# A change to a kernel

A Trainium2 kernel in raw Bass. Each change is traced through the code before it is run; then its result is given, and at the end why.

## The inputs

From the reference program:

~~~python
D_MODEL = 2048
BATCH = 1
SEQ = 256
DEPTH = 1
ATTN_HEADS = 8
HEAD_DIM = 128
ATTN_WIDTH = ATTN_HEADS * HEAD_DIM
CONV_WIDTH = D_MODEL // 2
CONV_K = 3
MOBA_BLOCK = 256
MOBA_TOP_K = 3
QUERY_CHUNK = 64
D_FF = 4 * D_MODEL
PLE_DIM = 256
RMS_EPS = 1e-6
IN_SIZES = (ATTN_WIDTH, ATTN_WIDTH, ATTN_WIDTH, CONV_WIDTH, CONV_WIDTH, CONV_WIDTH, D_MODEL, D_MODEL)
IN_COLS = sum(IN_SIZES)
N_MIXERS = 2
N_META = 16
CONV_WIDTH_2 = 31
HEAD_DIM_2 = 64
N_HEADS = D_MODEL // HEAD_DIM_2
N_KV_HEADS = N_HEADS // 8
GROUP = N_HEADS // N_KV_HEADS
WINDOW = 128
BLOCK = 128
N_BUCKETS = 32
MAX_DISTANCE = 128
D_FF_2 = ((8 * D_MODEL + 3 * 256 - 1) // (3 * 256)) * 256
QKV_WIDTH = (N_HEADS + 2 * N_KV_HEADS) * HEAD_DIM_2
LN_EPS = 1e-5
NEG_INF = -1e30
_drawn_inputs = setup_inputs
def setup_inputs(seed=0):
    out = dict(first_inputs(seed))
    for name, value in second_inputs(seed + 1).items():
        if name != "x":
            out[name + "_2"] = value
    return out
def setup_inputs(seed=0):
    import zlib
    import numpy as np
    out = dict(_drawn_inputs(seed))
    spreads = {}
    factors = {'g_q': 8.0,
     'g_k': 8.0,
     'g_ple': 8.0,
     'conv_b_in_2': 4.461,
     'conv_b_dw_2': 2.784,
     'conv_ln_g_2': 4.317,
     'conv_ln_b_2': 4.998,
     'conv_b_out_2': 3.063,
     'norm_mix_pre_2': 4.579,
     'norm_mix_post_2': 5.173,
     'norm_ffn_pre_2': 4.368,
     'norm_ffn_post_2': 6.367}
    for name, (base, spread) in spreads.items():
        noise = np.random.default_rng([zlib.crc32(name.encode()), seed]).standard_normal(out[name].shape)
        drawn = base * np.exp(spread * noise) if base else spread * noise
        out[name] = jnp.asarray(drawn.astype(out[name].dtype))
    for name, factor in factors.items():
        out[name] = (out[name] * factor).astype(out[name].dtype)
    return out
~~~

## The kernel

This version passes the check below. Parts that the changes do not touch are left out, as marked.

~~~python
from contextlib import ExitStack
import concourse.bass as bass
from concourse import mybir
F32 = mybir.dt.float32
F32R = mybir.dt.float32r
ALU = mybir.AluOpType
ACT = mybir.ActivationFunctionType
AX_X = mybir.AxisListType.X
ds = bass.ds
P = 128
D = 2048
T = 256
KT = D // P
HEADS, HD = 8, 128
# ... lines 15 to 18 left out
META = 16
TM = T + META
TAPS2 = 31
# ... lines 22 to 40 left out
    at, hp, unit = {}, 0, 0
    for name, n, per in sizes:
# ... lines 43 to 46 left out
def two_block_kernel(nc, io, out):
    at, _, UNITS = plan()
    with ExitStack() as ctx:
        def sb(name, shape, dt=F32, where=ctx):
            return where.enter_context(nc.sbuf_tensor(name, shape, dt))
        def sem(name):
            return ctx.enter_context(nc.semaphore(name))
        r = sb("r", [P, KT, T])
        A = sb("A", [P, KT, 2 * TM], F32R)
        B = sb("B", [P, KT, 2 * T], F32R)
# ... lines 57 to 59 left out
        work = sb("work", [P, 12804])
# ... lines 61 to 67 left out
        ident = sb("ident", [P, P])
        ones_r = sb("ones_r", [P, P], F32R)
        three = sb("three", [P, 1])
        gv = sb("gv", [P, 2, P])
        taps2 = sb("taps2", [P, KT, TAPS2])
# ... lines 73 to 75 left out
            S = sb("S", [P, 3 * P], F32, early)
# ... lines 77 to 81 left out
        gp = ctx.enter_context(nc.psum_tensor("gp", [P, 4, 512], F32))
        xp = ctx.enter_context(nc.psum_tensor("xp", [P, 4, 512], F32))
        ones = ones_r[:].bitcast(F32)
        sq_parts = B[:, KT - 2:KT, :]
        def part(M, which, i, n):
            a = which * (TM if M is A else T)
            return M[:, i:i + n, a:a + T] if isinstance(i, int) else M[:, ds(i, n), a:a + T]
        def both_parts(M, kt):
            return M[:, kt, :].rearrange("p (a t) -> p a t", a=2)[:, :, 0:T]
        def area(a, n, w):
            return work[:, a:a + n * w].rearrange("p (n w) -> p n w", n=n)
        qkv = work[:, 0:24 * T].rearrange("p (a h t) -> p a h t", a=3, h=HEADS)
        qkv_flat = area(0, 24, T)
        GA = area(24 * T, KT, T)
        cr = area(40 * T, CT, T)
        cin = area(48 * T, 2, T + 2)
        GC = area(0, KT, T)
# ... lines 99 to 110 stand in the diff
        F = area(0, KT, T)
        ot = work[:, KT * T:3 * KT * T].rearrange("p (a d) -> p a d", a=2)
        vec = {}
        for row, name in enumerate(["g_mix", "g_mlp", "g_ple"]):
            vec[name] = (0, 16 * row)
        vec["b_in"], vec["b_dw"], vec["ln_g"], vec["ln_b"] = (0, 48), (0, 80), (0, 96), (0, 112)
        for row, name in enumerate(["b_out", "mix_pre", "mix_post", "ffn_pre", "ffn_post"]):
            vec[name] = (1, 16 * row)
        vec["g_q"], vec["g_k"], vec["w_conv"] = (1, 80), (1, 81), (1, 82)
        def col(name, i):
            half, c = vec[name]
            return gv[:, half, ds(c + i, 1)]
        loaded = [sem(f"loaded{i}") for i in range(RING)]
        hi_ready, lo_ready, unit_used = sem("hi_ready"), sem("lo_ready"), sem("unit_used")
        cross_out, evacuated = sem("cross_out"), sem("evacuated")
        x_loaded = [sem(f"x_loaded{i}") for i in range(4)]
        v_loaded, late_loaded, gain_loaded = sem("v_loaded"), sem("late_loaded"), sem("gain_loaded")
        consts, consts0 = sem("consts"), sem("consts0")
        x_turned, x_hi, h1_ready = sem("x_turned"), sem("x_hi"), sem("h1_ready")
        vec_turned, vec_ready = sem("vec_turned"), sem("vec_ready")
        acc_ready, squared = sem("acc_ready"), sem("squared")
        stat_ready, var_ready, root_ready = sem("stat_ready"), sem("var_ready"), sem("root_ready")
        inverse_ready = sem("inverse_ready")
        newton, rstd_ready = sem("newton"), sem("rstd_ready")
        r_updated, r_hi, r_ready = sem("r_updated"), sem("r_hi"), sem("r_ready")
        qk_sq, qk_sum, qk_var, qk_ln, qk_root = sem("qk_sq"), sem("qk_sum"), sem("qk_var"), sem("qk_ln"), sem("qk_root")
        qk_newton, qk_rstd, qk_hat, vh_ready = sem("qk_newton"), sem("qk_rstd"), sem("qk_hat"), sem("vh_ready")
        scored, masked, maxed, neg_max, expd = sem("scored"), sem("masked"), sem("maxed"), sem("neg_max"), sem("expd")
        inv_sum, probs, turned, pt_copied = sem("inv_sum"), sem("probs"), sem("turned"), sem("pt_copied")
        pv_done, attn_hi, attn_ready = sem("pv_done"), sem("attn_hi"), sem("attn_ready")
        qkv_ready, ga_ready, gc_ready = sem("qkv_ready"), sem("ga_ready"), sem("gc_ready")
        cc_normed, cin_ready, cr_step = sem("cc_normed"), sem("cin_ready"), sem("cr_step")
        cb_normed, cb_mul, cb_hi, conv1_ready = sem("cb_normed"), sem("cb_mul"), sem("cb_hi"), sem("conv1_ready")
        ga_sig, ga_y, gc_sig, gc_y = sem("ga_sig"), sem("ga_y"), sem("gc_sig"), sem("gc_y")
# ... lines 145 to 150 stand in the diff
        c2_normed, c2_sig, c2_ready, c2_pad = sem("c2_normed"), sem("c2_sig"), sem("c2_ready"), sem("c2_pad")
        tap_done, v_ready = sem("tap_done"), sem("v_ready")
        ln_sq, ln_summed = sem("ln_sq"), sem("ln_summed")
        mean_ready, centred, ln_normed, ln_silu, ln_hi, ln_ready = (sem("mean_ready"), sem("centred"), sem("ln_normed"),
                                                                    sem("ln_silu"), sem("ln_hi"), sem("ln_ready"))
        post_normed, post_sq, out_last = sem("post_normed"), sem("post_sq"), sem("out_last")
        glu_normed, glu_sig, glu_mul, glu_hi, glu_ready = (sem("glu_normed"), sem("glu_sig"), sem("glu_mul"),
                                                           sem("glu_hi"), sem("glu_ready"))
        out_ready, out_turned, stored = sem("out_ready"), sem("out_turned"), sem("stored")
        out_copied = [sem("out_copied0"), sem("out_copied1")]
        def tiles(w):
            return w.rearrange("o (k p) n -> p (o k) n", p=P)
        W = {n: tiles(io[n]) for n in ("w_in", "w_attn_out", "w_conv_out", "w_o", "w_up", "w_down", "w_ple_gate",
# ... lines 164 to 167 left out
        def _(sp):
# ... lines 169 to 176 left out
            def panels(phase, w, its, col0, first_it=0, row0=0):
                n0 = at[phase][1]
                with sp.Fori(first_it, its) as it:
                    for j in range(2):
                        panel(n0 + 8 * it + 4 * j, 0, w, row0, KT, col0 + (2 * it + j) * HPW)
            def pairs(phase, wa, ca, wb, cb, its):
                n0 = at[phase][1]
                with sp.Fori(0, its) as it:
                    panel(n0 + 8 * it, 0, wa, 0, KT, ca + it * HPW)
                    panel(n0 + 8 * it + 4, 0, wb, 0, KT, cb + it * HPW)
# ... lines 187 to 192 left out
            xv = io["x"].rearrange("b (a p) d -> p (b a) d", p=P)
# ... lines 194 to 205 left out
            sp.dma_start(p_raw, io["p"].rearrange("a b (k p) d -> p (a b k) d", p=P)).then_inc(late_loaded, 16)
            sp.wait_ge(vh_ready, HEADS)
            sp.dma_start(meta_raw, io["meta_tokens_2"]).then_inc(late_loaded, 16)
# ... lines 209 to 235 left out
        def _(pe):
            def step(hp, j, n0, M, kt0=0, units=4, slot0=0, ready=None, after=None, meta=False):
                for u in range(units):
# ... lines 239 to 244 left out
                    for k in range(4):
                        kt = kt0 + 4 * u + k
                        first, last = u == 0 and k == 0, u == units - 1 and k == 3
                        for m in range(2):
                            c = k * HPW + m * P
                            hi, lo = whi[:, slot, c:c + P], wlo[:, slot, c:c + P]
                            bank = gp[:, 2 * j + m, :]
                            if meta:
                                o = bank[:, 0:TM]
                                nc.tensor.matmul(o, hi, M[:, kt, 0:TM], start=first, stop=False)
                                nc.tensor.matmul(o, hi, M[:, kt, TM:2 * TM], start=False, stop=False)
                                done = nc.tensor.matmul(o, lo, M[:, kt, 0:TM], start=False, stop=last)
                            else:
                                nc.tensor.matmul(bank.rearrange("p (a t) -> p a t", a=2), hi, both_parts(M, kt),
                                                 start=first, stop=False)
                                done = nc.tensor.matmul(bank[:, T:2 * T], lo, M[:, kt, 0:T], start=False, stop=last)
                    done.then_inc(unit_used, 1)
# ... lines 262 to 264 left out
            def body(phase, it, M, ready, hooks=None, kt0=0, meta=False):
                hp0, n0 = at[phase]
                for j in range(2):
                    after = {u - 4 * j: f for u, f in (hooks or {}).items() if u // 4 == j}
                    step(hp0 + 2 * it + j, j, n0 + 8 * it + 4 * j, M, kt0, ready=ready, after=after, meta=meta)
            def column_sums(k):
                pe.wait_ge(acc_ready, 9 * (k + 1))
                nc.tensor.matmul(xp[:, 0, 0:T], ones, acc[:, 0:T], start=True, stop=False)
                nc.tensor.matmul(xp[:, 0, 0:T], ones, acc[:, T:2 * T], start=False, stop=True).then_inc(stat_ready, 1)
            pe.wait_ge(consts, 4)
            for c in range(4):
# ... lines 276 to 279 left out
                for kk in range(4):
                    for t in range(2):
                        kt = 4 * c + kk
                        o = (kk % 2) * T + t * P
                        done = nc.tensor.transpose(gp[:, 2 * j + kk // 2, o:o + P], xt[:, t, kt * P:kt * P + P], ident[:])
                done.then_inc(x_turned, 1)
# ... lines 286 to 299 stand in the diff
                def f():
                    pe.wait_ge(qk_sq, 3 * h + 3)
                    if past(h):
# ... lines 303 to 309 stand in the diff
                    if past(h):
# ... lines 311 to 345 stand in the diff
            for phase, kt0, ready in (("attn_out", 0, (attn_ready, HEADS, 0)), ("conv_out", CT, (conv1_ready, 0, 2))):
                hp0, n0 = at[phase]
                with pe.Fori(0, 2) as it:
                    for j in range(4):
                        step(hp0 + 4 * it + j, j % 2, n0 + 8 * it + 2 * j, B, kt0, 2, 2 * (j % 2), ready)
            pe.wait_ge(late_loaded, 32)
            for k in range(2):
                for t in range(2):
                    nc.tensor.transpose(xp[:, 1, k * T + t * P:k * T + t * P + P], p_raw[:, t, k * P:k * P + P], ident[:])
            for k in range(KT):
                done = nc.tensor.transpose(xp[:, 2, k * META:(k + 1) * META], meta_raw[:, k * P:k * P + P],
                                           ident[0:META, 0:META])
# ... lines 358 to 367 stand in the diff
                pe.wait_ge(lo_ready, n0 + u + 1)
                for j in range(2):
                    pe.wait_ge(evacuated, XSLOTS + hp0 + 2 * u + j - 1)
                    for k in range(2):
                        for m in range(2):
# ... lines 373 to 375 left out
                            done = nc.tensor.matmul(gp[:, 2 * j + m, T:2 * T], wlo[:, u, c:c + P], pT[:, k, 0:T],
                                                    start=False, stop=(k == 1))
                    done.then_inc([ple_half, unit_used][j], 1)
            column_sums(1)
            with pe.Fori(0, 4) as rnd:
                for phase, M, ready in (("up0", B, (r_ready, 0, 4)), ("down0", A, (hidden_ready, 8 * rnd, 2))):
# ... lines 382 to 389 left out
            def conv2(it, after=None):
                hp0, n0 = at["conv2"]
                for j in range(2):
                    step(hp0 + 2 * it + j, j, n0 + 8 * it + 4 * j, A, ready=(r_ready, 32, 4), meta=True,
# ... lines 394 to 398 left out
            for h in range(8):
                pe.wait_ge(v_ready, h + 1)
                for m in range(2):
                    done = nc.tensor.matmul(xp[:, 0, 0:T], ones, V[:, 2 * h + m, :], start=(h + m == 0), stop=(h + m == 8))
            done.then_inc(stat_ready, 1)
            for h in range(8):
                pe.wait_ge(ln_sq, h + 1)
                for m in range(2):
                    done = nc.tensor.matmul(xp[:, 1, 0:T], ones, [sq, acc][h % 2][:, m * T:m * T + T],
                                            start=(h + m == 0), stop=(h + m == 8))
                done.then_inc(ln_summed if h < 7 else stat_ready, 1)
# ... lines 410 to 412 left out
            body("glu0", 0, A, (r_ready, 48, 4), {6: [lambda: column_sums(5)]})
# ... lines 414 to 430 left out
            for c in range(4):
# ... lines 432 to 434 left out
                for t in range(2):
                    for kk in range(4):
                        bank = (gp if c < 2 else xp)[:, 2 * (c % 2) + t, kk * P:kk * P + P]
                        done = nc.tensor.transpose(bank, r[:, 4 * c + kk, t * P:t * P + P], ident[:])
                done.then_inc(out_turned, 1)
        @block.scalar
        def _(act):
            def take_hi(n, q, slot):
                act.wait_ge(loaded[slot], 16 * q + 16)
                if not isinstance(n, int) or n >= RING:
                    act.wait_ge(unit_used, n - RING + 1)
                nc.scalar.activation(whi[:, slot, :], stage[:, slot, :], ACT.Copy).then_inc(hi_ready, 1)
            def convert(n0, q0, units=4, slot0=0):
                for u in range(units):
                    if not isinstance(n0, int) or n0 + u + RING < UNITS:
                        take_hi(n0 + u + RING, q0 + 1 + (slot0 + u) // RING, (slot0 + u) % RING)
            def take_cross(hp, j, units_done, waited=None, bias=None):
                act.wait_ge(*(waited or (unit_used, units_done)))
                act.wait_ge(evacuated, XSLOTS + hp)
                if bias is None:
                    nc.scalar.activation(cross[:], gp[:, 2 * j:2 * j + 2, T:2 * T], ACT.Copy).then_inc(cross_out, 1)
# ... lines 456 to 459 left out
            def body(phase, it, tail, units=None):
                hp0, n0 = at[phase]
                for j in range(2):
                    n = n0 + 8 * it + 4 * j
                    for u in range(4):
                        take_hi(n + RING + u, n0 // RING + 2 * it + j + 1, u)
                        if units and 4 * j + u in units:
                            for f in units[4 * j + u]:
                                f()
                    take_cross(hp0 + 2 * it + j, j, n + 4)
                    tail(it, j)
            def none(it, j):
                pass
# ... lines 473 to 489 stand in the diff
            for c in range(4):
                act.wait_ge(x_turned, c + 1)
                j = c % 2
                nc.scalar.activation(r[:, 4 * c:4 * c + 4, :].rearrange("p (a b) t -> p a (b t)", a=2),
                                     gp[:, 2 * j:2 * j + 2, :], ACT.Copy).then_inc(evacuated, 1)
                act.wait_ge(evacuated, c + 1)
# ... lines 496 to 505 stand in the diff
                def roots():
                    act.wait_ge(qk_var, h + 1)
                    if past(h):
                        act.wait_ge(qk_hat, 2 * h)
# ... lines 510 to 564 stand in the diff
                hp0, n0 = at[phase]
                with act.Fori(0, 2) as it:
                    for j in range(4):
                        n = n0 + 8 * it + 2 * j
                        convert(n, n0 // RING + 2 * it, 2, 2 * j)
# ... lines 570 to 572 left out
            nc.scalar.activation(pT[:, :, 0:T], xp[:, 1, :].rearrange("p (k t) -> p k t", k=2), ACT.Copy).then_inc(late_hi, 1)
            nc.scalar.activation(metaT[:].rearrange("p k t -> p (k t)"), xp[:, 2, 0:KT * META], ACT.Copy).then_inc(late_hi, 1)
            def hi_of_r(c0, M, gain, hp):
                act.wait_ge(r_updated, c0 + hp + 1)
                for m in range(2):
                    nc.scalar.activation(part(M, 0, 2 * hp + m, 1), r[:, ds(2 * hp + m, 1), :], ACT.Copy,
# ... lines 579 to 591 left out
            def ffn1(rnd, last):
                hp0, n0 = at["up0"]
                with act.Fori(0, 4) as it:
                    for j in range(2):
# ... lines 596 to 599 left out
                        nc.scalar.activation(part(A, 0, 4 * it + 2 * j, 2), s[:, j, :, 0:T], ACT.Copy).then_inc(up_hi, 1)
# ... lines 601 to 611 left out
            def gate_tail(it, j):
                hp = 2 * it + j
                act.wait_ge(gate_normed, hp + 1)
                nc.scalar.activation(s[:, j, :, 0:T], s[:, j, :, 0:T], ACT.Sigmoid).then_inc(gate_sig, 1)
                hi_of_r(40, A, "mix_pre", hp)
            body("gate", 0, root_first(2, gate_tail))
            act.wait_ge(meta_step, 6)
            nc.scalar.activation(A[:, :, T:TM], metaT, ACT.Copy).then_inc(meta_hi, 1)
            with act.Fori(1, 4) as it:
                body("gate", it, gate_tail)
            def conv2(it, first=False):
                hp0, n0 = at["conv2"]
                for j in range(2):
# ... lines 625 to 630 left out
                    nc.scalar.activation(s[:, j, :, :], gp[:, 2 * j:2 * j + 2, 0:TM], ACT.Copy).then_inc(evacuated, 1)
# ... lines 632 to 634 left out
                for m in range(2):
                    nc.scalar.activation(s[:, 1, m, :], s[:, 1, m, :], ACT.Sigmoid,
                                         bias=col("b_in", KT + 2 * it + m)).then_inc(c2_sig, 1)
# ... lines 638 to 667 left out
            def glu(rnd, it, hp_done=0):
                def tail(it, j):
                    if j == 1:
# ... lines 671 to 674 left out
                        nc.scalar.activation(root[:].rearrange("p (m t) -> p m t", m=2), s[:, 0, :, 0:T],
                                             ACT.Sigmoid).then_inc(glu_sig, 1)
                        act.wait_ge(glu_mul, 2 * c + 2)
                        nc.scalar.activation(B[:, ds(2 * it, 2), 0:T], s[:, 0, :, 0:T], ACT.Copy).then_inc(glu_hi, 1)
# ... lines 679 to 695 left out
            for c in range(4):
                act.wait_ge(out_turned, c + 1)
                bank = (gp if c < 2 else xp)[:, 2 * (c % 2), :]
                nc.scalar.activation(ot[:, 0, 512 * c:512 * c + 512], bank, ACT.Copy).then_inc(out_copied[0], 1)
# ... lines 700 to 705 left out
        def _(dve):
# ... lines 707 to 714 left out
            def add_up(hp, j, dst):
                dve.wait_ge(cross_out, hp + 1 - no_cross[0])
                nc.vector.tensor_tensor(dst, gp[:, 2 * j:2 * j + 2, 0:T], cross[:], ALU.add).then_inc(evacuated, 1)
# ... lines 718 to 721 left out
            def body(phase, it, tail, units=None):
                hp0, n0 = at[phase]
                for j in range(2):
                    for u in range(4):
                        take_lo(n0 + 8 * it + 4 * j + RING + u, u)
                        if units and 4 * j + u in units:
                            for f in units[4 * j + u]:
                                f()
                    tail(hp0 + 2 * it + j, it, j)
            def variance(k, n, eps, bank=0):
                dve.wait_ge(stat_ready, n + 1)
                nc.vector.tensor_scalar(var[:, 0:T], xp[:, bank, 0:T], 4.0 / D, 4.0 * eps, ALU.mult, ALU.add).then_inc(var_ready, 1)
# ... lines 734 to 741 left out
                nc.vector.scalar_tensor_tensor(t, t, 3.0, y, ALU.add, ALU.mult).then_inc(rstd_ready, 1)
# ... lines 743 to 749 left out
            dve.wait_ge(vec_ready, 1)
            for c in range(4):
                for kt in range(4 * c, 4 * c + 4):
                    dve.wait_ge(x_hi, kt + 1)
                    nc.vector.scalar_tensor_tensor(A[:, kt, TM:TM + T], r[:, kt, :], col("g_mix", kt),
                                                   A[:, kt, 0:T].bitcast(F32), ALU.mult, ALU.subtract).then_inc(h1_ready, 1)
                take_lo(c, c)
            def normed_into(dst, ready, first=None):
                def tail(hp, it, j):
                    d = dst(it, j)
                    add_up(hp, j, d)
                    if first and j == 0 and isinstance(it, int) and it == 0:
# ... lines 762 to 764 left out
            def past(h):
                return not isinstance(h, int) or h >= 1
            def norms(h):
                def variances():
                    dve.wait_ge(qk_sum, h + 1)
# ... lines 770 to 777 stand in the diff
                        dve.wait_ge(scored, h)
# ... lines 779 to 784 stand in the diff
                        dve.wait_ge(turned, h)
                    nc.vector.tensor_tensor(S[:], xp[:, 1, 0:3 * P], mask[:], ALU.add).then_inc(masked, 1)
                    dve.wait_ge(masked, h + 1)
                    nc.vector.tensor_reduce(small[:, 0, 0:1], S[:, 0:P], AX_X, ALU.max).then_inc(maxed, 1)
# ... lines 789 to 819 stand in the diff
                    return
                four = s[:].rearrange("p j m t -> p (j m) t")[:, :, 0:T]
                nc.vector.tensor_tensor(four, four, by_rstd(4), ALU.mult).then_inc(cc_normed, 1)
                dve.wait_ge(cc_normed, it + 1)
                nc.vector.tensor_tensor(cin[:, :, 2:T + 2], s[:, 0, :, 0:T], s[:, 1, :, 0:T], ALU.mult).then_inc(cin_ready, 1)
                dve.wait_ge(cin_ready, it + 1)
                for tap in range(3):
                    for m in range(2):
                        o, i = cr[:, ds(2 * it + m, 1), :], cin[:, m:m + 1, tap:tap + T]
                        w = col("w_conv", 8 * tap + 2 * it + m)
                        if tap == 0:
                            nc.vector.tensor_scalar(o, i, w, None, ALU.mult).then_inc(cr_step, 1)
                        else:
                            dve.wait_ge(cr_step, 6 * it + 2 * (tap - 1) + m + 1)
# ... lines 834 to 841 stand in the diff
                nc.vector.tensor_tensor(t, t, by_rstd(), ALU.mult).then_inc(cb_normed, 1)
                dve.wait_ge(cb_normed, 2 * it + j + 1)
                dve.wait_ge(cr_step, 24)
                nc.vector.tensor_tensor(t, t, cr[:, ds(4 * it + 2 * j, 2), :], ALU.mult).then_inc(cb_mul, 1)
# ... lines 846 to 852 stand in the diff
                body("gc", it, gc_tail)
            def attn_out_tail(hp, h, j):
                t, g = s[:, j, :, 0:T], GA[:, ds(2 * h, 2), :]
                add_up(hp, j, t)
                dve.wait_ge(ga_sig, h + 1)
                nc.vector.tensor_tensor(g, g, t, ALU.mult).then_inc(ga_y, 1)
            def conv_out_tail(hp, h, j):
                t = s[:, j, :, 0:T]
                add_up(hp, j, t)
                dve.wait_ge(gc_sig, h + 1)
                nc.vector.tensor_tensor(t, t, GC[:, ds(2 * h, 2), :], ALU.mult).then_inc(gc_y, 1)
                dve.wait_ge(gc_y, h + 1)
                dve.wait_ge(ga_y, 8)
                nc.vector.tensor_tensor(t, t, GA[:, ds(2 * h, 2), :], ALU.add).then_inc(merged, 1)
                dve.wait_ge(merged_hi, h + 1)
                nc.vector.tensor_tensor(part(A, 1, 2 * h, 2), t, part(A, 0, 2 * h, 2).bitcast(F32),
# ... lines 869 to 876 left out
            nc.vector.tensor_tensor(pT[:, :, T:2 * T], xp[:, 1, :].rearrange("p (k t) -> p k t", k=2),
                                    pT[:, :, 0:T].bitcast(F32), ALU.subtract).then_inc(p_ready, 1)
            def update_r(hp, h, j, c0, M, gain):
                t, rr = s[:, j, :, 0:T], r[:, ds(2 * h, 2), :]
                add_up(hp, j, t)
# ... lines 882 to 887 stand in the diff
            for u in range(4):
                for j in range(2):
                    add_up(hp0 + 2 * u + j, j, PP[:, 4 * u + 2 * j:4 * u + 2 * j + 2, :])
                take_lo(n0 + u + RING, u)
            variance(1, 1, RMS_EPS)
            dve.wait_ge(meta_sum, 1)
            nc.vector.tensor_scalar(var[:, T:TM], xp[:, 1, 0:META], 4.0 / D, 4.0 * RMS_EPS, ALU.mult, ALU.add).then_inc(meta_var, 1)
            def ffn1(rnd, last):
                hp0, n0 = at["up0"]
                with dve.Fori(0, 4) as it:
                    for j in range(2):
# ... lines 899 to 906 left out
                        nc.vector.tensor_tensor(part(A, 1, 4 * it + 2 * j, 2), t, part(A, 0, 4 * it + 2 * j, 2).bitcast(F32),
# ... lines 908 to 916 left out
            def gate_tail(hp, it, j):
                h, t, rr = 2 * it + j, s[:, j, :, 0:T], r[:, ds(4 * it + 2 * j, 2), :]
                add_up(hp, j, t)
                if j == 0 and isinstance(it, int):
# ... lines 921 to 925 left out
                nc.vector.tensor_tensor(rr, rr, t, ALU.add).then_inc(r_updated, 1)
                lo_of_r(16, A, "mix_pre", h)
# ... lines 928 to 931 left out
            def conv2(it, first=False):
# ... lines 933 to 938 left out
                for m in range(2):
                    dve.wait_ge(c2_sig, 2 * it + m + 1)
                    o = cin2[:, ds(2 * it + m, 1), :]
                    for dst, a, b in ((o[:, :, PAD2 + META:LEN2], 0, T), (o[:, :, PAD2:PAD2 + META], T, TM)):
                        last = nc.vector.scalar_tensor_tensor(dst, s[:, 0, m:m + 1, a:b], col("b_in", 2 * it + m),
# ... lines 944 to 947 left out
                for tap in range(TAPS2):
                    for m in range(2):
                        o = odd[:, m:m + 1, :] if tap % 2 else V[:, ds(2 * it + m, 1), :]
                        i, w = cin2[:, ds(2 * it + m, 1), tap:tap + T], taps2[:, ds(2 * it + m, 1), tap]
                        done = 2 * TAPS2 * it + 2 * tap + m
                        if tap == 0:
                            nc.vector.tensor_scalar(o, i, w, col("b_dw", 2 * it + m), ALU.mult, ALU.add).then_inc(tap_done, 1)
                        elif tap == 1:
                            nc.vector.tensor_scalar(o, i, w, None, ALU.mult).then_inc(tap_done, 1)
                        else:
                            dve.wait_ge(tap_done, done - 3)
                            nc.vector.scalar_tensor_tensor(o, i, w, o, ALU.mult, ALU.add).then_inc(tap_done, 1)
                dve.wait_ge(tap_done, 2 * TAPS2 * it + 2 * TAPS2)
                v = V[:, ds(2 * it, 2), :]
                nc.vector.tensor_tensor(v, v, odd, ALU.add).then_inc(v_ready, 1)
# ... lines 963 to 968 left out
            nc.vector.tensor_scalar(var[:, T:2 * T], xp[:, 0, 0:T], 1.0 / D, None, ALU.mult).then_inc(mean_ready, 1)
# ... lines 970 to 1023 left out
            def back_tail(first):
                def tail(hp, it, j):
# ... lines 1026 to 1028 left out
                    else:
                        t = s[:, j, :, 0:T]
                        add_up(hp, j, t)
                        nc.vector.tensor_tensor(f, f, t, ALU.add).then_inc(r_updated, 1)
# ... lines 1033 to 1051 left out
            for h in range(OUT_POOL, 8):
                dve.wait_ge(post_normed, 16 + 2 * h + 2)
                o = r[:, 2 * h:2 * h + 2, :]
                nc.vector.tensor_tensor(o, o, F[:, 2 * h:2 * h + 2, :], ALU.add).then_inc(out_last, 1)
# ... lines 1056 to 1060 left out
        def _(pool):
            nc.gpsimd.memset(ident[:], 0.0).then_inc(consts0, 1)
# ... lines 1063 to 1082 left out
            def add_squares(k, h, src, nsq):
# ... lines 1084 to 1086 left out
                nc.gpsimd.tensor_tensor(acc[:], acc[:], sq[:], ALU.add).then_inc(acc_ready, 1)
# ... lines 1088 to 1093 left out
            def attention(h):
                pool.wait_ge(qkv_ready, 8)
                nc.gpsimd.tensor_tensor(two(sq), qkv[:, 0:2, ds(h, 1), :].rearrange("p a h t -> p (a h) t"),
                                        qkv[:, 0:2, ds(h, 1), :].rearrange("p a h t -> p (a h) t"), ALU.mult).then_inc(qk_sq, 1)
                nc.gpsimd.tensor_tensor(two(sq_parts[:, 0, :]), qkv[:, 0:2, ds(h, 1), :].rearrange("p a h t -> p (a h) t"),
                                        qkv[:, 0:2, ds(h, 1), :].rearrange("p a h t -> p (a h) t"), ALU.mult).then_inc(qk_sq, 1)
# ... lines 1100 to 1114 left out
                nc.gpsimd.tensor_copy(vh[:].unsqueeze(1), qkv[:, 2, ds(h, 1), :]).then_inc(vh_ready, 1)
# ... lines 1116 to 1124 left out
            nc.gpsimd.tensor_tensor(meta_sq, metaT, metaT, ALU.mult).then_inc(meta_step, 1)
# ... lines 1126 to 1129 left out
            nc.gpsimd.tensor_tensor(mt, my, my, ALU.mult).then_inc(meta_step, 1)
            pool.wait_ge(meta_step, 2)
            nc.gpsimd.tensor_tensor(mt, mt, mv, ALU.mult).then_inc(meta_step, 1)
            pool.wait_ge(meta_step, 3)
            nc.gpsimd.tensor_tensor(mt, three[:].broadcast_to([P, META]), mt, ALU.subtract).then_inc(meta_step, 1)
            pool.wait_ge(meta_step, 4)
            nc.gpsimd.tensor_tensor(my, my, mt, ALU.mult)
            half, c = vec["mix_pre"]
            nc.gpsimd.tensor_tensor(metaT, metaT, gv[:, half, c:c + KT].unsqueeze(2).broadcast_to([P, KT, META]),
                                    ALU.mult).then_inc(meta_step, 1)
            pool.wait_ge(meta_step, 5)
            nc.gpsimd.tensor_tensor(metaT, metaT, my.unsqueeze(1).broadcast_to([P, KT, META]), ALU.mult).then_inc(meta_step, 1)
            squares_of_r(2, 32, 16)
            pool.wait_ge(meta_hi, 1)
            nc.gpsimd.tensor_tensor(A[:, :, TM + T:2 * TM], metaT, A[:, :, T:TM].bitcast(F32), ALU.subtract).then_inc(meta_ready, 1)
# ... lines 1145 to 1166 left out
            for h in range(9):
                if h < 8:
                    pool.wait_ge(post_normed, 2 * h + 2)
                    o = r[:, 2 * h:2 * h + 2, :]
                    nc.gpsimd.tensor_tensor(o, o, U[:, 2 * h:2 * h + 2, :], ALU.add).then_inc(r_updated, 1)
                if h >= 1:
                    pool.wait_ge(post_sq, h)
                    pool.wait_ge(acc_ready, 9 * 5 + h)
                    nc.gpsimd.tensor_tensor(acc[:], acc[:], sq[:], ALU.add).then_inc(acc_ready, 1)
# ... lines 1176 to 1179 left out
            for h in range(OUT_POOL):
                pool.wait_ge(post_normed, 16 + 2 * h + 2)
                o = r[:, 2 * h:2 * h + 2, :]
                nc.gpsimd.tensor_tensor(o, o, F[:, 2 * h:2 * h + 2, :], ALU.add).then_inc(out_ready, 1)
# ... lines 1184 to 1187 left out
def kernel(**inputs):
# ... lines 1189 to 1193 left out
    arrays, io = {}, {}
    for name in _INS:
        a = _np.ascontiguousarray(inputs[name])
        arrays[f"in_{name}"] = a
        io[name] = nc.dram_tensor(f"in_{name}", a.shape, _mybir.dt.from_np(a.dtype), kind="ExternalInput").ap()
# ... lines 1199 to 1202 left out
~~~

## The check

Each version is built for the chip and then run in the instruction-level simulator with its race detector on. The run must end, and the outputs must be finite and agree with the reference within bounds. A version can fail by a data race, a semaphore race, a deadlock, NaN or inf, wrong values, a read of memory that it has not written, or a refusal by the build. The simulator fills memory that was never written with NaN and refuses most reads of bytes that still belong to an earlier tile. The race detector takes semaphore waits and drains, with what follows from them, as order. Queue order serves between TensorE's matmuls and transposes, except in the row-tile case below; on another engine it does not order a compute instruction's write after an earlier compute instruction's read, whatever the distance. It also counts as data races, when nothing orders them, two engines on one PSUM bank and 32-partition quadrant, reads included; two matmuls from different row tiles of one tiling mode into one bank and quadrant; and two Pool instructions in which different Q7 cores both read or both write the same 16 partitions, the cores being counted from each operand's start partition. A wait on an engine's compute instruction covers its earlier compute instructions. Most reads of SBUF or PSUM bytes last written under another tensor's name are refused, padding included.

## Change 1, to the kernel above

~~~diff
--- before.py
+++ after.py
@@ -99,12 +99,13 @@
         PP = area(24 * T, KT, T)
         first_gain = work[0:KT, 2 * P:3 * P]
         xt = work[:, 24 * T:40 * T].rearrange("p (a d) -> p a d", a=2)
-        V1, V2 = work[:, 0:P], work[:, P:2 * P]
+        V1, V2 = work[:, 40 * T:40 * T + P], work[:, 40 * T + P:40 * T + 2 * P]
         taps_raw = work[0:TAPS2, 4096:4096 + D]
         meta_raw = work[0:META, 16 * T:16 * T + D]
         p_raw = work[:, 40 * T:42 * T].rearrange("p (a d) -> p a d", a=2)
         metaT = work[:, 42 * T:43 * T].rearrange("p (k t) -> p k t", t=META)
         meta_sq = work[:, 43 * T:44 * T].rearrange("p (k t) -> p k t", t=META)
+        meta_acc = work[:, 44 * T:44 * T + META]
         cin2 = area(0, KT, LEN2)
         V = area(KT * LEN2, KT, T)
         U = area(KT * LEN2 + KT * T, KT, T)
@@ -145,6 +146,7 @@
         merged, merged_hi, merged_ready = sem("merged"), sem("merged_hi"), sem("merged_ready")
         late_turned, late_hi, p_ready, ple_half = sem("late_turned"), sem("late_hi"), sem("p_ready"), sem("ple_half")
         meta_step, meta_sum, meta_var, meta_act = sem("meta_step"), sem("meta_sum"), sem("meta_var"), sem("meta_act")
+        meta_acc_ready = sem("meta_acc_ready")
         meta_hi, meta_ready = sem("meta_hi"), sem("meta_ready")
         up_step, up_hi, hidden_ready = sem("up_step"), sem("up_hi"), sem("hidden_ready")
         gate_normed, gate_sig, gate_mul = sem("gate_normed"), sem("gate_sig"), sem("gate_mul")
@@ -286,14 +288,6 @@
                 if c == 0:
                     pe.wait_ge(gain_loaded, 16)
                     nc.tensor.transpose(xp[:, 1, 0:KT], first_gain, ident[0:KT, 0:KT]).then_inc(vec_turned, 1)
-            pe.wait_ge(v_loaded, 16 * 18)
-            pe.wait_ge(vec_ready, 1)
-            nc.tensor.transpose(xp[:, 0, 0:P], V1, ident[:])
-            nc.tensor.transpose(xp[:, 0, P:P + 106], V2[0:106, :], ident[0:106, 0:106]).then_inc(vec_turned, 1)
-            for k in range(KT):
-                done = nc.tensor.transpose(xp[:, 1, k * TAPS2:(k + 1) * TAPS2], taps_raw[:, k * P:k * P + P],
-                                           ident[0:TAPS2, 0:TAPS2])
-            done.then_inc(vec_turned, 1)
             def past(h):
                 return not isinstance(h, int) or h >= 1
             def norms(h):
@@ -303,7 +297,7 @@
                         pe.wait_ge(qk_var, h)
                     nc.tensor.matmul(xp[:, 0, :], ones_r[:], sq_parts[:, 0, :], start=True, stop=False)
                     nc.tensor.matmul(xp[:, 0, :], ones_r[:], sq_parts[:, 1, :], start=False, stop=True).then_inc(qk_sum, 1)
-                return {4: [f]}
+                return f
             def scores(h):
                 def f():
                     pe.wait_ge(qk_hat, 2 * h + 2)
@@ -311,35 +305,51 @@
                         pe.wait_ge(masked, h)
                     nc.tensor.matmul(xp[:, 1, 0:P], qk[:, 0, 0:P], qk[:, 1, 0:P], start=True, stop=True)
                     nc.tensor.matmul(xp[:, 1, P:3 * P], qk[:, 0, P:T], qk[:, 1, :], start=True, stop=True).then_inc(scored, 1)
-                def turn():
+                return f
+            def turn(h):
+                def f():
                     pe.wait_ge(probs, 2 * h + 2)
                     pe.wait_ge(vh_ready, h + 1)
                     if past(h):
-                        pe.wait_ge(attn_ready, h)
+                        pe.wait_ge(pt_copied, 2 * h)
                     for c in range(3):
                         nc.tensor.transpose(xp[:, 2, c * P:c * P + P], S[:, c * P:c * P + P], ident[:])
                     nc.tensor.transpose(xp[:, 3, 0:P], vh[:, 0:P], ident[:])
                     nc.tensor.transpose(xp[:, 3, P:2 * P], vh[:, P:2 * P], ident[:]).then_inc(turned, 1)
-                return {2: [f], 6: [turn]}
+                return f
             def output(h):
                 def f():
                     pe.wait_ge(pt_copied, 2 * h + 2)
+                    if past(h):
+                        pe.wait_ge(attn_ready, h)
                     nc.tensor.matmul(xp[:, 3, T:2 * T], vt[:, 0:P], PT[:, 0:2 * P], start=True, stop=False)
                     nc.tensor.matmul(xp[:, 3, T + P:2 * T], vt[:, P:2 * P], PT[:, 2 * P:3 * P], start=False,
                                      stop=True).then_inc(pv_done, 1)
-                return {0: [f]}
+                return f
+            def beside(i):
+                if not isinstance(i, int):
+                    return {3: [turn(i - 1)], 4: [scores(i), norms(i + 1)], 5: [output(i - 1)]}
+                return {3: [turn(i - 1)] if i else [], 4: ([scores(i)] if i < HEADS else []) + ([norms(i + 1)] if i + 1 < HEADS else []),
+                        5: [output(i - 1)] if i else []}
             h1 = (h1_ready, 0, 4)
             body("qkv", 0, A, h1, {4: [lambda: column_sums(0)]})
+            pe.wait_ge(v_loaded, 16 * 18)
+            nc.tensor.transpose(xp[:, 2, 0:P], V1, ident[:])
+            nc.tensor.transpose(xp[:, 2, P:P + 106], V2[0:106, :], ident[0:106, 0:106]).then_inc(vec_turned, 1)
+            for k in range(KT):
+                done = nc.tensor.transpose(xp[:, 3, k * TAPS2:(k + 1) * TAPS2], taps_raw[:, k * P:k * P + P],
+                                           ident[0:TAPS2, 0:TAPS2])
+            done.then_inc(vec_turned, 1)
             with pe.Fori(1, 5) as it:
                 body("qkv", it, A, h1)
-            body("qkv", 5, A, h1, norms(0))
-            body("ga", 0, A, h1, {**scores(0), **norms(1)})
+            body("qkv", 5, A, h1, {4: [norms(0)]})
+            body("ga", 0, A, h1, beside(0))
             with pe.Fori(1, 4) as it:
-                body("ga", it, A, h1, {**output(it - 1), **scores(it), **norms(it + 1)})
+                body("ga", it, A, h1, beside(it))
             with pe.Fori(0, 3) as it:
-                body("ccx", it, A, h1, {**output(it + 3), **scores(it + 4), **norms(it + 5)})
-            body("ccx", 3, A, h1, {**output(6), **scores(7)})
-            body("cb", 0, A, h1, output(7))
+                body("ccx", it, A, h1, beside(it + 4))
+            body("ccx", 3, A, h1, beside(7))
+            body("cb", 0, A, h1, beside(8))
             body("cb", 1, A, h1)
             with pe.Fori(0, 4) as it:
                 body("gc", it, A, h1)
@@ -358,10 +368,8 @@
             done.then_inc(late_turned, 1)
             with pe.Fori(0, 4) as it:
                 body("w_o", it, A, (merged_ready, 0, 2))
-            pe.wait_ge(meta_step, 1)
-            for k in range(KT):
-                done = nc.tensor.matmul(xp[:, 1, 0:META], ones, meta_sq[:, k, :], start=(k == 0), stop=(k == KT - 1))
-            done.then_inc(meta_sum, 1)
+            pe.wait_ge(meta_acc_ready, 1)
+            nc.tensor.matmul(xp[:, 1, 0:META], ones, meta_acc, start=True, stop=True).then_inc(meta_sum, 1)
             pe.wait_ge(p_ready, 1)
             hp0, n0 = at["ple"]
             for u in range(4):
@@ -473,17 +481,18 @@
             def root_of(k):
                 act.wait_ge(inverse_ready, k + 1)
                 nc.scalar.activation(root[:, 0:T], root[:, 0:T], ACT.Sqrt).then_inc(root_ready, 1)
+            act.dma_start(first_gain, io["g_mix"].rearrange("o (k p) -> (o k) p", p=P)).then_inc(gain_loaded, 16)
             order = [("g_mix", 0, 0), ("g_mlp", 0, 16), ("g_ple", 0, 32), ("conv_b_in_2", 0, 48), ("conv_b_dw_2", 0, 80),
                      ("conv_ln_g_2", 0, 96), ("conv_ln_b_2", 0, 112), ("conv_b_out_2", 1, 0), ("norm_mix_pre_2", 1, 16),
                      ("norm_mix_post_2", 1, 32), ("norm_ffn_pre_2", 1, 48), ("norm_ffn_post_2", 1, 64), ("g_q", 1, 80),
                      ("g_k", 1, 81)]
-            act.dma_start(first_gain, io["g_mix"].rearrange("o (k p) -> (o k) p", p=P)).then_inc(gain_loaded, 16)
-            for name, half, row in order:
+            def load_vector(name, half, row):
                 n = io[name].shape[1] // P
                 act.dma_start([V1, V2][half][row:row + n, :], io[name].rearrange("o (k p) -> (o k) p", p=P)).then_inc(v_loaded, 16)
-            for t in range(3):
+            def load_conv(t):
                 act.dma_start(V2[82 + 8 * t:90 + 8 * t, :], io["w_conv"][0, t:t + 1, :].rearrange("o (k p) -> (o k) p", p=P)).then_inc(v_loaded, 16)
-            act.dma_start(taps_raw, io["conv_w_dw_2"].rearrange("o t d -> (o t) d")).then_inc(v_loaded, 16)
+            vectors = [lambda a=a: load_vector(*a) for a in order] + [lambda t=t: load_conv(t) for t in range(3)]
+            vectors.append(lambda: act.dma_start(taps_raw, io["conv_w_dw_2"].rearrange("o t d -> (o t) d")).then_inc(v_loaded, 16))
             act.wait_ge(vec_turned, 1)
             nc.scalar.activation(gv[:, 0, 0:KT], xp[:, 1, 0:KT], ACT.Copy).then_inc(vec_ready, 1)
             act.wait_ge(vec_ready, 1)
@@ -496,10 +505,6 @@
                 for kt in range(4 * c, 4 * c + 4):
                     nc.scalar.activation(A[:, kt, 0:T], r[:, kt, :], ACT.Copy, scale=col("g_mix", kt)).then_inc(x_hi, 1)
                 take_hi(c, 0, c)
-            act.wait_ge(vec_turned, 3)
-            nc.scalar.activation(gv[:, 0, KT:P], xp[:, 0, KT:P], ACT.Copy)
-            nc.scalar.activation(gv[:, 1, 0:106], xp[:, 0, P:P + 106], ACT.Copy)
-            nc.scalar.activation(taps2[:].rearrange("p k t -> p (k t)"), xp[:, 1, 0:KT * TAPS2], ACT.Copy).then_inc(vec_ready, 1)
             def past(h):
                 return not isinstance(h, int) or h >= 1
             def norms(h):
@@ -510,55 +515,68 @@
                     nc.scalar.activation(root[:], var[:], ACT.Ln).then_inc(qk_ln, 1)
                     act.wait_ge(qk_ln, h + 1)
                     nc.scalar.activation(root[:], root[:], ACT.Exp, scale=-0.5).then_inc(qk_root, 1)
-                return {6: [roots]}
-            def scores(h):
+                return roots
+            def exponentials(h):
                 def exps():
                     act.wait_ge(neg_max, h + 1)
                     for qt, (a, b) in enumerate(((0, P), (P, 3 * P))):
                         nc.scalar.activation(S[:, a:b], S[:, a:b], ACT.Exp, bias=small[:, 1, qt:qt + 1], scale=SCALE,
                                              accum_out=small[:, 2, qt:qt + 1]).then_inc(expd, 1)
+                return exps
+            def turn(h):
                 def copies():
                     act.wait_ge(turned, h + 1)
                     if past(h):
                         act.wait_ge(pv_done, h)
                     nc.scalar.activation(PT[:], xp[:, 2, 0:3 * P], ACT.Copy).then_inc(pt_copied, 1)
                     nc.scalar.activation(vt[:], xp[:, 3, 0:2 * P], ACT.Copy).then_inc(pt_copied, 1)
-                return {4: [exps], 7: [copies]}
+                return copies
             def output(h):
                 def hi():
                     act.wait_ge(pv_done, h + 1)
                     nc.scalar.activation(B[:, ds(h, 1), 0:T], xp[:, 3:4, T:2 * T], ACT.Copy).then_inc(attn_hi, 1)
-                return {1: [hi]}
+                return hi
+            def beside(i):
+                if not isinstance(i, int):
+                    return {4: [turn(i - 1)], 6: [output(i - 1), norms(i + 1)], 7: [exponentials(i)]}
+                return {4: [turn(i - 1)] if i else [], 6: ([output(i - 1)] if i else []) + ([norms(i + 1)] if i + 1 < HEADS else []),
+                        7: [exponentials(i)] if i < HEADS else []}
             def root_first(k, tail):
                 def f(it, j):
                     if j == 0:
                         root_of(k)
                     tail(it, j)
                 return f
-            body("qkv", 0, root_first(0, none))
+            body("qkv", 0, root_first(0, none), {u: vectors[3 * u:3 * u + 3] for u in range(6)})
+            act.wait_ge(vec_turned, 3)
+            nc.scalar.activation(gv[:, 0, KT:P], xp[:, 2, KT:P], ACT.Copy)
+            nc.scalar.activation(gv[:, 1, 0:106], xp[:, 2, P:P + 106], ACT.Copy)
+            nc.scalar.activation(taps2[:].rearrange("p k t -> p (k t)"), xp[:, 3, 0:KT * TAPS2], ACT.Copy).then_inc(vec_ready, 1)
             with act.Fori(1, 5) as it:
                 body("qkv", it, none)
-            body("qkv", 5, none, norms(0))
-            body("ga", 0, none, {**scores(0), **norms(1)})
+            body("qkv", 5, none, {6: [norms(0)]})
+            body("ga", 0, none, beside(0))
             with act.Fori(1, 4) as it:
-                body("ga", it, none, {**output(it - 1), **scores(it), **norms(it + 1)})
+                body("ga", it, none, beside(it))
             with act.Fori(0, 3) as it:
-                body("ccx", it, none, {**output(it + 3), **scores(it + 4), **norms(it + 5)})
-            body("ccx", 3, none, {**output(6), **scores(7)})
+                body("ccx", it, none, beside(it + 4))
+            body("ccx", 3, none, beside(7))
             def cb_tail(it, j):
                 hp = 2 * it + j
                 act.wait_ge(cb_mul, hp + 1)
                 nc.scalar.activation(B[:, ds(CT + 2 * hp, 2), 0:T], s[:, j, :, 0:T], ACT.Copy).then_inc(cb_hi, 1)
-            body("cb", 0, cb_tail, output(7))
+            body("cb", 0, cb_tail, beside(8))
             body("cb", 1, cb_tail)
+            def gc_tail(it, j):
+                o = GC[:, ds(4 * it + 2 * j, 2), :]
+                act.wait_ge(gc_ready, 2 * it + j + 1)
+                nc.scalar.activation(o, o, ACT.Sigmoid).then_inc(gc_sig, 1)
             with act.Fori(0, 4) as it:
-                body("gc", it, none)
+                body("gc", it, gc_tail)
             def attn_out_tail(hp, j):
                 act.wait_ge(ga_ready, 8)
                 nc.scalar.activation(GA[:, ds(2 * hp, 2), :], GA[:, ds(2 * hp, 2), :], ACT.Sigmoid).then_inc(ga_sig, 1)
             def conv_out_tail(hp, j):
-                act.wait_ge(gc_ready, 8)
-                nc.scalar.activation(GC[:, ds(2 * hp, 2), :], GC[:, ds(2 * hp, 2), :], ACT.Sigmoid).then_inc(gc_sig, 1)
                 act.wait_ge(merged, hp + 1)
                 nc.scalar.activation(part(A, 0, 2 * hp, 2), s[:, j % 2, :, 0:T], ACT.Copy).then_inc(merged_hi, 1)
             for phase, tail in (("attn_out", attn_out_tail), ("conv_out", conv_out_tail)):
@@ -770,8 +788,8 @@
                     if past(h):
                         dve.wait_ge(qk_rstd, h)
                     nc.vector.tensor_scalar(var[:], xp[:, 0, :], 4.0 / HD, 4.0 * RMS_EPS, ALU.mult, ALU.add).then_inc(qk_var, 1)
-                return {5: [variances]}
-            def scores(h):
+                return variances
+            def hat(h):
                 def hats():
                     dve.wait_ge(qk_rstd, h + 1)
                     if past(h):
@@ -779,6 +797,8 @@
                     for i, g in enumerate(("g_q", "g_k")):
                         nc.vector.scalar_tensor_tensor(qk[:, i:i + 1, :], qkv[:, i, ds(h, 1), :], col(g, 0),
                                                        root[:, i * T:(i + 1) * T].unsqueeze(1), ALU.mult, ALU.mult).then_inc(qk_hat, 1)
+                return hats
+            def scores(h):
                 def maxima():
                     dve.wait_ge(scored, h + 1)
                     if past(h):
@@ -789,31 +809,37 @@
                     nc.vector.tensor_reduce(small[:, 0, 1:2], S[:, P:3 * P], AX_X, ALU.max).then_inc(maxed, 1)
                     dve.wait_ge(maxed, 2 * h + 2)
                     nc.vector.tensor_scalar(small[:, 1, :], small[:, 0, :], -SCALE, None, ALU.mult).then_inc(neg_max, 1)
+                return maxima
+            def probability(h):
                 def probabilities():
                     dve.wait_ge(expd, 2 * h + 2)
                     nc.vector.reciprocal(small[:, 3, :], small[:, 2, :]).then_inc(inv_sum, 1)
                     dve.wait_ge(inv_sum, h + 1)
                     for qt, (a, b) in enumerate(((0, P), (P, 3 * P))):
                         nc.vector.tensor_scalar(S[:, a:b], S[:, a:b], small[:, 3, qt:qt + 1], None, ALU.mult).then_inc(probs, 1)
-                return {1: [hats], 3: [maxima], 5: [probabilities]}
+                return probabilities
             def output(h):
                 def lo():
                     dve.wait_ge(attn_hi, h + 1)
                     nc.vector.tensor_tensor(B[:, ds(h, 1), T:2 * T], xp[:, 3:4, T:2 * T], B[:, ds(h, 1), 0:T].bitcast(F32),
                                             ALU.subtract).then_inc(attn_ready, 1)
-                return {2: [lo]}
-            def merge(*hooks):
-                return {u: [f for h in hooks for f in h.get(u, [])] for u in range(8)}
+                return lo
+            def beside(i):
+                if not isinstance(i, int):
+                    return {1: [probability(i - 1), hat(i)], 5: [norms(i + 1)], 6: [scores(i)], 7: [output(i - 1)]}
+                return {1: ([probability(i - 1)] if i else []) + ([hat(i)] if i < HEADS else []),
+                        5: [norms(i + 1)] if i + 1 < HEADS else [], 6: [scores(i)] if i < HEADS else [],
+                        7: [output(i - 1)] if i else []}
             qkv_tail = normed_into(lambda it, j: qkv_flat[:, ds(4 * it + 2 * j, 2), :], qkv_ready,
                                    lambda: variance(0, 0, RMS_EPS))
             body("qkv", 0, qkv_tail)
             with dve.Fori(1, 5) as it:
                 body("qkv", it, qkv_tail)
-            body("qkv", 5, qkv_tail, norms(0))
+            body("qkv", 5, qkv_tail, {5: [norms(0)]})
             ga_tail = normed_into(lambda it, j: GA[:, ds(4 * it + 2 * j, 2), :], ga_ready)
-            body("ga", 0, ga_tail, merge(scores(0), norms(1)))
+            body("ga", 0, ga_tail, beside(0))
             with dve.Fori(1, 4) as it:
-                body("ga", it, ga_tail, merge(output(it - 1), scores(it), norms(it + 1)))
+                body("ga", it, ga_tail, beside(it))
             def ccx_tail(hp, it, j):
                 add_up(hp, j, s[:, j, :, 0:T])
                 if j == 0:
@@ -834,8 +860,8 @@
                             nc.vector.scalar_tensor_tensor(o, i, w, o, ALU.mult, ALU.add).then_inc(cr_step, 1)
             dve.wait_ge(consts, 5)
             with dve.Fori(0, 3) as it:
-                body("ccx", it, ccx_tail, merge(output(it + 3), scores(it + 4), norms(it + 5)))
-            body("ccx", 3, ccx_tail, merge(output(6), scores(7)))
+                body("ccx", it, ccx_tail, beside(it + 4))
+            body("ccx", 3, ccx_tail, beside(7))
             def cb_tail(hp, it, j):
                 t = s[:, j, :, 0:T]
                 add_up(hp, j, t)
@@ -846,7 +872,7 @@
                 dve.wait_ge(cb_hi, 2 * it + j + 1)
                 o = ds(CT + 4 * it + 2 * j, 2)
                 nc.vector.tensor_tensor(B[:, o, T:2 * T], t, B[:, o, 0:T].bitcast(F32), ALU.subtract).then_inc(conv1_ready, 2)
-            body("cb", 0, cb_tail, output(7))
+            body("cb", 0, cb_tail, beside(8))
             body("cb", 1, cb_tail)
             gc_tail = normed_into(lambda it, j: GC[:, ds(4 * it + 2 * j, 2), :], gc_ready)
             with dve.Fori(0, 4) as it:
@@ -882,6 +908,8 @@
                 nc.vector.tensor_tensor(rr, rr, t, ALU.add).then_inc(r_updated, 1)
                 if M is not None:
                     lo_of_r(c0, M, gain, h)
+            dve.wait_ge(meta_step, 1)
+            nc.vector.tensor_reduce(meta_acc, meta_sq.rearrange("p k t -> p t k"), AX_X, ALU.add).then_inc(meta_acc_ready, 1)
             with dve.Fori(0, 4) as it:
                 body("w_o", it, lambda hp, it, j: update_r(hp, 2 * it + j, j, 0, B, "g_mlp"))
             hp0, n0 = at["ple"]
~~~

### Trace

1. Hunks in order.
- V1/V2 move from columns 0:256 of `work` to 40*T. `meta_acc` is added at 44*T, and `meta_acc_ready` is new.
- PE: the early vector/taps transposes move after qkv trip 0 and go to xp banks 2 and 3. Hooks become `beside(i)`. `turn` waits `pt_copied` instead of `attn_ready`, and `output` gains `attn_ready`. The meta sum becomes one matmul.
- ACT: 18 DMAs spread over units 0..5, gv/taps2 copies later, hooks reordered, GC sigmoid moved into `gc_tail`.
- DVE: hooks reordered, `tensor_reduce` into `meta_acc` before w_o.

2. Moved bytes, T=256. V1/V2 occupy columns 10240:10496. `xt` ends at 10240 and `cin` starts at 12288, so both are clear. `cr` (10240:12288) is first written in ccx, whose tail needs later PE matmuls than the transposes reading V1. `taps_raw` (4096:6144) is qkv rows 16..23, written from trip 4. Trip 0 writes rows 0..3, columns 0:1024, covering `first_gain` but not `taps_raw`. `first_gain` is read by PE before any qkv matmul, and `add_up` waits `cross_out`, which follows `unit_used`. Both overwrites are ordered.

3. Is every transposed byte loaded? V1 rows are 16+16+16+32+16+16+16 = 128. V2 has 80 + g_q + g_k + 24 = 106 rows, and only `V2[0:106]` is read. DMAs are 14+3+1 = 18 and the slices `3u:3u+3`, u=0..5, cover 18. `v_loaded` 288 is the full total, so no partial completion meets it. Taps fill 16*31 = 496 columns, under 512.

4. Can the new `v_loaded` place hang? PE waits after unit 7 of trip 0. ACT issues the last DMAs at position 5. ACT position p needs PE unit p, and none of PE's trip 0 needs the vectors. ACT's `root_of(0)` after unit 3 needs `column_sums(0)` at PE unit 4, whose hi copy came at ACT position 0. ACT then waits `vec_turned` 3 (1+1+1). No cycle appears.

5. Removed PE `wait_ge(vec_ready, 1)` guarded bank 1 against ACT's first gv read. The next bank 1 write is `scores(0)`, after `qk_hat` 2, a DVE increment behind DVE's own `vec_ready` 1. Banks 2 and 3 are next written by `turn(0)` after `probs`, which follows `expd`, an ACT instruction behind its copies of those banks. `col("g_q")` in hats follows `qk_rstd`, which descends from `qk_root`, later on ACT than the gv copies. A hidden early wait for `vec_ready` 2 cannot be seen.

6. Attention order in slot i. DVE: 1 probability(i-1), hat(i); 5 norms(i+1); 6 maxima(i); 7 lo(i-1). PE: 3 turn(i-1); 4 scores(i), norms(i+1); 5 output(i-1). ACT: 4 copies(i-1); 6 hi(i-1), roots(i+1); 7 exps(i).

Slot 0: hat(0) gives `qk_hat` 2, scores gives `scored` 1, maxima gives `neg_max` 1, exps gives `expd` 2.
Slot 1: probability(0) waits `expd` 2 and gives `probs` 2; turn(0) gives `turned` 1; copies give `pt_copied` 2; output gives `pv_done` 1; hi, then lo give `attn_ready` 1. The traced wait `pt_copied` >= 0 holds at once.
Slot 4 is ccx trip 0: `turn(3)` waits `probs` 8 and `pt_copied` 6.
Slot 8 is cb 0: only head 7 remains, `probs` 16 and `attn_ready` 8.

7. Can the stream wait in a ring? DVE position 1 precedes PE hook 3, which precedes ACT 4. PE hook 5 needs ACT 4, while ACT 4 needs PE unit 4 and hook 3 only. ACT 6 needs PE 5 and DVE 5. DVE 5 needs PE 4. DVE 6 needs ACT's `take_hi` at position 6, issued before ACT's hooks there. ACT 7 needs DVE 6, and DVE 7 needs ACT 6. Acyclic. In Pool's `attention(h)` the vh copy must follow the transpose of vh(h-1), at hook 3 of slot h; the next squares are needed at hook 4. That fits if Pool's newton precedes that wait; those lines are left out.

8. Does `turn(h)` hit bank 3 while head h-1's output is read? `attn_ready` was dropped there. `turn(h)` waits `probs` 2h+2, issued by DVE at position 1, after `lo(h-1)` at position 7 of the previous slot. A wait on that instruction covers earlier DVE ones, and `lo` itself waited `attn_hi`, covering ACT's read. `pt_copied` 2h covers ACT's reads of banks 2 and 3. Closed by `pe.wait_ge(probs, 2 * h + 2)`.

9. Other buffers. Maxima(i) overwrites S after `turned` i, meaning turn(i-1) has read it. PT/vt: `pv_done` h. qk: `scored` h. root: `qk_hat` 2h. Bank 0: `qk_var` h; bank 1: `masked` h. `small[:, 1]` is rewritten after probability(i-1) waited for both exps. `small[:, 3]`: `turned` implies `probs`, so its earlier reads are over. sq_parts (B rows 14, 15) is last read in slot 6; conv rows 14, 15 come in cb 1.

10. GC sigmoid: ACT waits `gc_ready` 1..8, issued after normalisation into the same rows. It works in place and increments `gc_sig` to 8; conv_out waits h+1. DVE's tail hp needs only the `cross_out` that ACT issued before its tail, so no cycle arises.

11. Meta reduce: 16x16 from SBUF viewed as [P,16,16], reduced over k into [P,16] fp32, legal on DVE. Addition order changes only rounding; the matmul sums partitions as before. `meta_acc` (11264:11280) lies past `meta_sq` (ends 11264). Its old `cr` reads precede `cb_mul`, then `cb_hi`, which DVE waited. `meta_acc_ready` orders the PE read, and comes after DVE's pT read of bank 1.

12. Could `dve.wait_ge(meta_step, 1)` before w_o hang? It moves a dependency ahead of w_o. The late transposes and ACT copies of metaT precede w_o. Pool's lines 1116 to 1124 before `meta_sq` are left out; squares of r placed there would wait on w_o and deadlock. Nothing printed shows that, so no fault rests on it.

13. Printed lines close each hazard. The riskiest access is `turn` writing bank 3, closed by the `probs` wait. The residual risk is Pool's hidden order before `meta_step` 1. The version is expected to pass.

Verdict before the run: it passes the check (chance of passing: 77 in 100).

### Result

The version passed the check.

## Why change 1 passed

A near version failed with a data race:

~~~text
RaceCondition: Single-core race (core 0)
WRITE(work) without proper synchronization with prior op WRITE(work) that updates gain_loaded to 16, but this WRITE only waited on gain_loaded >= 0. Both are SDMA packets (numbered per (queue, engine) ring, over the whole run, in the order their producers registered them): prior is packets on HWDGE queue of Activation (qActDynamicHW) engines 0,1,2,3,4,5,6,7,8,9,10,11,12,13,14,15 (#0 on engine 0); current is packets on HWDGE queue of Activation (qActDynamicHW) engines 0,1,2,3,4,5,6,7,8,9,10,11,12,13,14,15 (#1 on engine 0): same ring (engine 0), but no packet from #0 up to (not including) #1 car [cut]
[cut]
~~~

From that version to this one:

~~~diff
--- before.py
+++ after.py
@@ -487,5 +487,4 @@
                      ("norm_mix_post_2", 1, 32), ("norm_ffn_pre_2", 1, 48), ("norm_ffn_post_2", 1, 64), ("g_q", 1, 80),
                      ("g_k", 1, 81)]
-            act.dma_start(first_gain, io["g_mix"].rearrange("o (k p) -> (o k) p", p=P)).then_inc(gain_loaded, 16)
             def load_vector(name, half, row):
                 n = io[name].shape[1] // P
~~~

The change moves the `first_gain` load ahead of `order`. The tight spot is that exactly one DMA may write those bytes and raise `gain_loaded`. The near version differs only by a second, identical `act.dma_start(first_gain, ...)` after `order`. Its message names two Activation-queue DMA writes to `work`. The earlier takes `gain_loaded` to 16, and the later "only waited on gain_loaded >= 0". Sharing one queue does not order the two writes; the Trainium skill's DMA page says only the first DMA's full completion semaphore does. Two DMAs on one semaphore could also fill `pe.wait_ge(gain_loaded, 16)` with mixed engine increments. With the duplicate gone, 16 means that the single load has landed before PE transposes `first_gain`.

The other moved loads keep the rule. The 18 vector and taps DMAs write disjoint bytes, and PE waits for their full total, `16 * 18`.

The riskiest reordering drops `attn_ready` from `turn`. There `pe.wait_ge(probs, 2 * h + 2)` holds: `probability(h)` is issued on DVE after `lo` of head h-1, which reads bank 3 and had waited for ACT's `attn_hi`. The added `attn_ready` wait in `output` guards the region T:2T of that bank.

On a chip. No chip run of this version is shown, and a pass in the simulator leaves that open.

The trace in hindsight. The forecast was right. Steps 6 to 8 decided it: the slot-by-slot order of the hooks and the `probs` wait that protects bank 3. Step 1 leaves out the move of the `first_gain` load, and no step counts the writers behind `gain_loaded`; step 3 does that only for `v_loaded`, so the near version's hazard went unexamined. Step 5 set aside a hidden `vec_ready` wait, step 7 rested on Pool's left-out order after the squares, and step 12 on the left-out Pool lines before `meta_sq`. The pass settles these as far as the simulator's order and deadlock checks go.

To carry over. When a change moves a DMA load, check that the old copy is gone: a second load into the same bytes on the same queue, with no wait on the first's completion between them, is an unordered write, and it makes a wait for less than the full total of a shared completion count ambiguous.
